# A change to a kernel

A Trainium2 kernel in Tile. Each change is traced through the code before it is run; then its result is given, and at the end why.

## The inputs

From the reference program:

~~~python
D_MODEL = 1024
BATCH = 1
SEQ = 256
DEPTH = 1
BRANCH_W = D_MODEL // 2
POOL_WINDOWS = (2, 4, 8, 16)
N_POOL_GROUPS = len(POOL_WINDOWS)
POOL_GROUP_W = BRANCH_W // N_POOL_GROUPS
DILATED_GROUPS = ((128, 1), (512, 4), (2048, 16))
N_ATT_GROUPS = len(DILATED_GROUPS)
HEAD_DIM = 64
HEADS_PER_GROUP = BRANCH_W // HEAD_DIM
N_ATT_HEADS = N_ATT_GROUPS * HEADS_PER_GROUP
QKV_W = N_ATT_HEADS * HEAD_DIM
Q_BLOCK = 128
NUM_BUCKETS = 32
MAX_DISTANCE = 1024
IN_W = 2 * BRANCH_W + 3 * QKV_W + BRANCH_W + 2 * D_MODEL
RMS_EPS = 1e-6
NEG_INF = -1e30
DEPTH_2 = 2
N_MIXERS = 2
N_CONV_LAYERS = (DEPTH_2 + N_MIXERS - 1) // N_MIXERS
N_ATTN_LAYERS = DEPTH_2 // N_MIXERS
CONV_WIDTH = 3
N_HEADS = 16
N_KV_HEADS = 4
HEAD_DIM_2 = D_MODEL // N_HEADS
GROUP = N_HEADS // N_KV_HEADS
WINDOW = 128
BLOCK = 128
NEG_INF_2 = -1e30
N_BUCKETS = 32
MAX_DISTANCE_2 = 128
PEER_HEADS = 8
N_KEYS = 128
N_EXPERTS = N_KEYS * N_KEYS
PEER_TOPK = 16
QUERY_DIM = 256
SUB_DIM = QUERY_DIM // 2
def setup_inputs(seed=0):
    out = dict(first_inputs(seed))
    for name, value in second_inputs(seed + 1).items():
        if name != "x":
            out[name + "_2"] = value
    return out
def setup_inputs(seed=0):
    import zlib
    import numpy as np
    out = dict(_drawn_inputs(seed))
    spreads = {}
    factors = {'b_gate': 8.0,
     'attn_norm_g_2': 8.0,
     'attn_sink_2': 8.0,
     'rel_bias_2': 8.0,
     'ffn_norm_g_2': 8.0,
     'peer_w_q_2': 3.716,
     'peer_subkeys_2': 3.732,
     'peer_u_2': 4.127,
     'peer_v_2': 3.7,
     'final_norm_g_2': 2.873}
    for name, (base, spread) in spreads.items():
        noise = np.random.default_rng([zlib.crc32(name.encode()), seed]).standard_normal(out[name].shape)
        drawn = base * np.exp(spread * noise) if base else spread * noise
        out[name] = __import__('jax').numpy.asarray(drawn.astype(out[name].dtype))
    for name, factor in factors.items():
        out[name] = (out[name] * factor).astype(out[name].dtype)
    return out
~~~

## The kernel

This version passes the check below. Parts that the changes do not touch are left out, as marked.

~~~python
from contextlib import ExitStack
import numpy as np
import concourse.bass as bass
import concourse.tile as tile
from concourse import mybir
from concourse._compat import with_exitstack
from concourse.masks import make_identity
F32 = mybir.dt.float32
F32R = mybir.dt.float32r
BF16 = mybir.dt.bfloat16
U32 = mybir.dt.uint32
AF = mybir.ActivationFunctionType
OP = mybir.AluOpType
AX = mybir.AxisListType
PSUM = bass.MemoryType.PSUM
T, D, P = 256, 1024, 128
# ... lines 17 to 25 stand in the diff
]
@with_exitstack
def two_blocks(ctx: ExitStack, tc: tile.TileContext, io, out):
    nc = tc.nc
    V, S, G, PE, SY = nc.vector, nc.scalar, nc.gpsimd, nc.tensor, nc.sync
    const = ctx.enter_context(tc.tile_pool(name="const", bufs=1))
    stream = ctx.enter_context(tc.tile_pool(name="stream", bufs=1))
    small = ctx.enter_context(tc.tile_pool(name="small", bufs=2))
    p_mm = ctx.enter_context(tc.tile_pool(name="p_mm", bufs=2, space=PSUM))
    p_tr = ctx.enter_context(tc.tile_pool(name="p_tr", bufs=2, space=PSUM))
    p_acc = ctx.enter_context(tc.tile_pool(name="p_acc", bufs=4, space=PSUM))
    def bank(which, name):
        return which.tile([P, 512], F32, tag="b", name=name)
# ... lines 39 to 45 stand in the diff
    G.iota(iota_f, pattern=[[1, P]], base=0, channel_multiplier=0,
           allow_small_or_imprecise_dtypes=True)
# ... lines 48 to 69 stand in the diff
        S.copy(out=hi, in_=raw)
        on_pool = pool_share and count[0] % pool_share == 0
        (G if on_pool else V).tensor_tensor(out=lo, in0=raw, in1=hi.bitcast(F32), op=OP.subtract)
        return hi, lo
    def products(ps, pairs, first, last):
        n = len(pairs)
        for i, ((ah, al), (bh, bl)) in enumerate(pairs):
            PE.matmul(out=ps, lhsT=ah, rhs=bh, start=first and i == 0, stop=False)
            PE.matmul(out=ps, lhsT=ah, rhs=bl, start=False, stop=False)
            PE.matmul(out=ps, lhsT=al, rhs=bh, start=False, stop=last and i == n - 1)
    def dense_t(src, acts, pool_share=0):
        ah, al = acts
        hi, lo = split(fetch(src), pool_share)
        ps = bank(p_mm, "mm")[:, :T]
# ... lines 84 to 126 stand in the diff
        hi = pool.tile([P, n], F32R, tag=tag + "h", name=tag + "h", bufs=bufs)
        lo = pool.tile([P, n], F32R, tag=tag + "l", name=tag + "l", bufs=bufs)
        S.copy(out=hi, in_=src)
        V.tensor_tensor(out=lo, in0=src, in1=hi.bitcast(F32), op=OP.subtract)
        return hi, lo
    def transpose_p(pool, pieces, name):
        t = pool.tile([P, len(pieces) * P], F32, tag=name, name=name)
        for i in range(0, len(pieces), 4):
            n = min(4, len(pieces) - i)
            ps = bank(p_acc, "tr")
            for m in range(n):
                PE.transpose(ps[:, m * P:(m + 1) * P], pieces[i + m], ident)
            dst = t[:, i * P:(i + n) * P]
            if (i // 4) % 2 == 0:
                S.copy(out=dst, in_=ps[:, :n * P])
            else:
# ... lines 143 to 152 stand in the diff
            pool_scale = b1.tile([P, 4], F32, name="pool_scale")
            SY.dma_start(out=pool_scale, in_=io["pool_scale"])
# ... lines 155 to 173 stand in the diff
                    for kk in range(2):
                        k = 2 * c + kk
                        s = slice(kk * 512, (kk + 1) * 512)
                        for a in range(2):
                            products(acc[a], [((acts[0][:, k, a * P:(a + 1) * P],
                                                acts[1][:, k, a * P:(a + 1) * P]),
# ... lines 180 to 241 stand in the diff
                w = 1
                nxt = w2.tile([P, n], F32, tag="win", name="win")
                V.tensor_tensor(out=nxt[:, 1:n], in0=cur[:, 1:n], in1=cur[:, 0:n - 1], op=OP.add)
                cur, lo, hi = nxt, 1, n
                while w < half:
                    nxt = w2.tile([P, n], F32, tag="win", name="win")
# ... lines 248 to 254 stand in the diff
                PE.matmul(out=ps, lhsT=w_pool[:, g], rhs=pooled, start=True, stop=True)
                y = w2.tile([P, T], F32, tag="y", name="y")
# ... lines 257 to 300 stand in the diff
                S.copy(out=gb, in_=dense_t(io["conv_w_in"][n], acts))
                gc = w2.tile([P, T], F32, tag="gc", name="gc")
                S.copy(out=gc, in_=dense_t(io["conv_w_in"][8 + n], acts))
                pr = w2.tile([P, T + 2], F32, tag="pr", name="pr")
                V.memset(pr[:, 0:1], 0.0)
                V.memset(pr[:, T + 1:T + 2], 0.0)
                V.tensor_tensor(out=pr[:, 1:T + 1], in0=dense_t(io["conv_w_in"][16 + n], acts),
                                in1=gc, op=OP.mult)
                y = w2.tile([P, T], F32, tag="y", name="y")
                V.tensor_scalar(y, pr[:, 0:T], taps[:, 0, n:n + 1], None, op0=OP.mult)
                for w in (1, 2):
                    V.scalar_tensor_tensor(out=y, in0=pr[:, w:w + T], scalar=taps[:, w, n:n + 1],
                                           in1=y, op0=OP.mult, op1=OP.add)
# ... lines 314 to 324 stand in the diff
            bias = b1.tile([P, 16, 384], F32, name="bias2")
# ... lines 326 to 332 stand in the diff
            for n in range(2):
                S.copy(out=k_t[:, n], in_=dense_t(io["attn_w_qk"][8 + n], acts))
            acc = [bank(p_acc, "acc")[:, :256] for _ in range(2)]
            for c in range(2):
                hi, lo = split(fetch(io["attn_w_v"][c]))
                for kk in range(4):
                    k = 4 * c + kk
                    s = slice(kk * 256, (kk + 1) * 256)
                    for a in range(2):
                        products(acc[a], [((acts[0][:, k, a * P:(a + 1) * P],
                                            acts[1][:, k, a * P:(a + 1) * P]),
# ... lines 344 to 396 stand in the diff
                two = es1.enter_context(tc.tile_pool(name="two", bufs=2))
                sv = [one.tile([P, 16, 16], F32, name=f"sv{a}") for a in range(2)]
                si = [one.tile([P, 16, 16], U32, name=f"si{a}") for a in range(2)]
                for n in range(16):
# ... lines 401 to 407 stand in the diff
                    for a in range(2):
                        PE.matmul(out=sc[:, a * P:(a + 1) * P], lhsT=q[:, a * P:(a + 1) * P],
                                  rhs=sk[:, n % 2], start=True, stop=True)
                    for a in range(2):
                        s = sc[:, a * P:(a + 1) * P]
                        rest = two.tile([P, P], F32, tag="rest", name="rest")
                        V.max(out=sv[a][:, n, 0:8], in_=s)
                        V.max_index(out=si[a][:, n, 0:8], in_max=sv[a][:, n, 0:8], in_values=s)
                        V.match_replace(out=rest, in_to_replace=sv[a][:, n, 0:8], in_values=s,
                                        imm_value=LOWEST)
                        V.max(out=sv[a][:, n, 8:16], in_=rest)
                        V.max_index(out=si[a][:, n, 8:16], in_max=sv[a][:, n, 8:16], in_values=rest)
                ij = one.tile([P, 2, T], BF16, name="ij")
                gt = [one.tile([P, T], BF16, name=f"gt{i}") for i in range(3)]
                state = {}
                def candidates(a, part):
                    c = one.tile([P, 4, 112], F32, tag="cand", name="cand")
                    v4 = sv[a].rearrange("q (h p) k -> q h p k", p=2)[:, 4 * part:4 * part + 4]
                    for a0, na, nb, c0 in ((0, 4, 16, 0), (4, 12, 4, 64)):
                        V.tensor_tensor(
                            out=c[:, :, c0:c0 + na * nb].rearrange("q h (a b) -> q h a b", b=nb),
                            in0=v4[:, :, 0, a0:a0 + na].unsqueeze(3).to_broadcast([P, 4, na, nb]),
                            in1=v4[:, :, 1, 0:nb].unsqueeze(2).to_broadcast([P, 4, na, nb]),
                            op=OP.add)
# ... lines 432 to 436 left out
                def best(a, h):
                    c, tv, pos = state["c"][:, h % 4], state["tv"][:, h], state["pos"][:, h]
                    rest = two.tile([P, 112], F32, tag="rest", name="rest")
# ... lines 440 to 504 left out
                def scatter(tg, done):
# ... lines 506 to 519 left out
                    dst = X[:, tg].rearrange("p i t -> p t i")
# ... lines 521 to 526 left out
                for a in range(2):
                    for part in range(2):
                        jobs.append(lambda a=a, part=part: candidates(a, part))
                        jobs += [lambda a=a, h=h: best(a, h) for h in range(4 * part, 4 * part + 4)]
                    jobs.append(lambda a=a: (ranks(a), weights(a)))
                    jobs += [lambda a=a, s=s, p=p: keys(a, s, p) for s in range(2) for p in range(2)]
                    jobs.append(lambda a=a: turn(a))
                J1 = 40
                at = {}
                for i, job in enumerate(jobs):
                    at.setdefault(i * J1 // len(jobs), []).append(job)
                for tg in range(64):
                    at.setdefault(J1 + tg * (P - J1) // 64, []).append(tg)
                ready = 0
                for i in range(P):
                    for job in at.get(i, []):
# ... lines 543 to 547 left out
                    ps = dense_t(io["peer_u"][l, i], acts, 4).rearrange("p (g t) -> p g t", t=4)
                    if ready:
                        h = two.tile([P, 64, 4], F32, tag="h", name="h")
                        S.activation(out=h[:, :ready], in_=ps[:, :ready], func=AF.Gelu)
                        V.tensor_tensor(out=X[:, :ready, i], in0=X[:, :ready, i], in1=h[:, :ready],
                                        op=OP.mult)
                    if ready < 64:
# ... lines 555 to 561 stand in the diff
                    lo = va.tile([P, T], F32R, tag="al", name="al")
                    S.copy(out=hi.rearrange("p (g t) -> p g t", t=4), in_=src)
# ... lines 564 to 582 stand in the diff
    gqa_mixer()
    peer(1)
    finish()
def _bucket(rel, n_buckets, max_distance):
    f = np.float32
    half = n_buckets // 2
    exact = half // 2
    n = np.abs(rel)
    nf = np.maximum(n, 1).astype(f)
    large = exact + (np.log(nf / f(exact)) / f(np.log(max_distance / exact))
                     * f(half - exact)).astype(np.int32)
    large = np.minimum(large, half - 1)
    return np.where(rel > 0, half, 0) + np.where(n < exact, n, large)
def _layout(a):
    f = np.float32
    def cols(w, n0, n1):
        return w[:, n0:n1].reshape(-1, P, (n1 - n0) // P, P).transpose(2, 1, 0, 3).reshape(
            (n1 - n0) // P, P, -1)
# ... lines 601 to 607 stand in the diff
    o["b_gate"] = per_partition(a["b_gate"][0].reshape(-1))
    rel = (np.arange(384) - P)[None, :] - np.arange(P)[:, None]
    bias = np.empty((P, 8, 3, 384), f)
    for g, (n_side, dil) in enumerate(((64, 1), (64, 4), (64, 16))):
        ok = (rel % dil == 0) & (np.abs(rel) <= n_side * dil)
        t = a["rel_bias"][_bucket(rel, 32, 1024)][:, :, 8 * g:8 * g + 8].transpose(0, 2, 1)
        bias[:, :, g] = np.where(ok[:, None, :], t, f(NEG))
    o["bias_1"] = bias
    t = a["rel_bias_2"][_bucket(rel, 32, 128)].transpose(0, 2, 1)
    o["bias_2"] = np.where((np.abs(rel) <= 128)[:, None, :], t, f(NEG))
    o["w_pool"] = a["w_pool"][0].transpose(1, 0, 2)
    o["pool_scale"] = per_partition(a["pool_scale"][0])
    pos = np.arange(T)
    inv = []
    for win in (2, 4, 8, 16):
# ... lines 623 to 645 stand in the diff
    o["peer_v"] = a["peer_v_2"]
    o["final_g"] = a["final_norm_g_2"]
    return {n: np.ascontiguousarray(o[n]) for n in NAMES}
def kernel(**inputs):
    import concourse.bacc as _bacc
    from concourse.bass_utils import run_bass_kernel_spmd as _run
    laid = _layout({n: np.asarray(v) for n, v in inputs.items()})
    nc = _bacc.Bacc("TRN2", target_bir_lowering=False, num_devices=1,
                    dynamic_dma_scratch_size=1024)
    io, arrays = {}, {}
    for n, v in laid.items():
        arrays[f"in_{n}_dram"] = v
        io[n] = nc.dram_tensor(f"in_{n}_dram", v.shape, mybir.dt.from_np(v.dtype),
                               kind="ExternalInput").ap()
    out = nc.dram_tensor("out_0_dram", (1, T, D), F32, kind="ExternalOutput").ap()
    with tile.TileContext(nc) as tc:
        two_blocks(tc, io, out)
    r = _run(nc, [arrays], core_ids=[0])
    return r.results[0]["out_0_dram"]
~~~

## The check

Each version is built for the chip and then run in the instruction-level simulator with its race detector on. The run must end, and the outputs must be finite and agree with the reference within bounds. A version can fail by a data race, a semaphore race, a deadlock, NaN or inf, wrong values, a read of memory that it has not written, or a refusal by the build. The simulator fills memory that was never written with NaN and refuses most reads of bytes that still belong to an earlier tile. Tile gives a tile its slot at its first write; tiles of one tag take their slots in the order in which the code first writes them, while other ready work may be reordered; a deadlock over slots is found when the kernel is built. The race detector takes semaphore waits and drains, with what follows from them, as order. Queue order serves between TensorE's matmuls and transposes, except in the row-tile case below; on another engine it does not order a compute instruction's write after an earlier compute instruction's read, whatever the distance. It also counts as data races, when nothing orders them, two engines on one PSUM bank and 32-partition quadrant, reads included; two matmuls from different row tiles of one tiling mode into one bank and quadrant; and two Pool instructions in which different Q7 cores both read or both write the same 16 partitions, the cores being counted from each operand's start partition. A wait on an engine's compute instruction covers its earlier compute instructions. Most reads of SBUF or PSUM bytes last written under another tensor's name are refused, padding included.

## Change 1, to the kernel above

~~~diff
--- before.py
+++ after.py
@@ -17,9 +17,10 @@
 EPS = 1e-6
 NEG = -1e30
 LOWEST = -3.0e38
+AHEAD = 200
 NAMES = [
     "x", "norm_gain", "w_qk", "w_v", "w_rest", "b_gate", "bias_1", "w_pool", "pool_scale",
-    "inv_count", "w_proj_a", "w_proj_b", "w_out", "final_gain",
+    "inv_count", "w_proj", "w_out", "final_gain",
     "conv_g", "conv_w_in", "conv_w", "conv_w_out",
     "attn_g", "attn_w_qk", "attn_w_v", "attn_sink", "attn_w_o", "bias_2",
     "ffn_g", "peer_w_q", "peer_subkeys", "peer_u", "peer_v", "final_g",
@@ -39,7 +40,9 @@
     ident = const.tile([P, P], F32, name="ident")
     make_identity(nc, ident)
     x = const.tile([P, 2, D], F32, name="x")
-    SY.dma_start(out=x, in_=io["x"].rearrange("(a p) d -> p a d", p=P))
+    sums = [const.tile([P, 2], F32, name=f"ss{a}") for a in range(2)]
+    for a in range(2):
+        (SY, S)[a].dma_start(out=x[:, a], in_=io["x"][a * P:(a + 1) * P])
     xh = const.tile([P, 8, T], F32R, name="xh")
     xl = const.tile([P, 8, T], F32R, name="xl")
     iota_f = const.tile([P, P], BF16, name="iota_f")
@@ -48,22 +51,15 @@
     iota_4 = const.tile([P, P, 4], BF16, name="iota_4")
     G.iota(iota_4, pattern=[[1, P], [0, 4]], base=0, channel_multiplier=0,
            allow_small_or_imprecise_dtypes=True)
-    eps = const.tile([P, 1], F32, name="eps")
-    V.memset(eps, EPS)
-    def param(name, shape):
-        t = const.tile(shape, F32, name="c_" + name)
-        SY.dma_start(out=t, in_=io[name])
-        return t
-    norm_gain = param("norm_gain", [P, 8])
-    conv_g = param("conv_g", [P, 8])
-    attn_g = param("attn_g", [P, 8])
-    ffn_g = param("ffn_g", [P, 2, 8])
     count = [0]
     def fetch(src):
         raw = stream.tile([P, D], F32, tag="raw", name="raw", bufs=4)
         SY.dma_start(out=raw, in_=src)
         return raw
     def split(raw, pool_share=0):
+        with tc.high_priority(offset=AHEAD):
+            return split_now(raw, pool_share)
+    def split_now(raw, pool_share):
         count[0] += 1
         hi = stream.tile([P, D], F32R, tag="hi", name="hi", bufs=2)
         lo = stream.tile([P, D], F32R, tag="lo", name="lo", bufs=2)
@@ -84,43 +80,75 @@
         products(ps, [((hi[:, k * P:(k + 1) * P], lo[:, k * P:(k + 1) * P]), (ah[:, k], al[:, k]))
                       for k in range(8)], True, True)
         return ps
-    def rows_into(acc, act, wt, first, last):
-        (ah, al), (hi, lo) = act, wt
-        for a in range(2):
-            for w, (l, r) in enumerate(((ah, hi), (ah, lo), (al, hi))):
-                for half in range(2):
-                    PE.matmul(out=acc[a][half], lhsT=l[:, a * P:(a + 1) * P],
-                              rhs=r[:, half * 512:(half + 1) * 512],
-                              start=first and w == 0, stop=last and w == 2)
+    def rows_into(acc, n, tile_of, skew=2):
+        late = []
+        def row(i, a, act, wt):
+            (ah, al), (hi, lo) = act, wt
+            s = slice(a * P, (a + 1) * P)
+            for half in range(2):
+                d = slice(half * 512, (half + 1) * 512)
+                for w, (l, r) in enumerate(((ah, hi), (ah, lo), (al, hi))):
+                    PE.matmul(out=acc[a][half], lhsT=l[:, s], rhs=r[:, d],
+                              start=i == 0 and w == 0, stop=i == n - 1 and w == 2)
+        for i in range(n):
+            act, wt = tile_of(i)
+            row(i, 0, act, wt)
+            if i < n - skew:
+                row(i, 1, act, wt)
+            else:
+                late.append((i, act, wt))
+        for i, act, wt in late:
+            row(i, 1, act, wt)
     def accumulators():
         return [[bank(p_acc, "acc") for _ in range(2)] for _ in range(2)]
+    def sum_squares(a, half):
+        k = 4 * a + 2 * half
+        S.activation(out=xl[:, k:k + 2].rearrange("p k t -> p (k t)"),
+                     in_=x[:, a, half * 512:(half + 1) * 512], func=AF.Square,
+                     accum_out=sums[a][:, half:half + 1])
     def add_to_x(acc):
         for a in range(2):
             for half in range(2):
                 s = slice(half * 512, (half + 1) * 512)
                 V.tensor_tensor(out=x[:, a, s], in0=acc[a][half], in1=x[:, a, s], op=OP.add)
-    def inverse_rms(a, scratch):
-        ss = small.tile([P, 1], F32, tag="ss", name="ss")
-        S.activation(out=scratch, in_=x[:, a], func=AF.Square, accum_out=ss)
+                sum_squares(a, half)
+    def inverse_rms(a):
+        ss = sums[a]
+        m = small.tile([P, 1], F32, tag="ms", name="ms")
+        V.tensor_tensor(out=m, in0=ss[:, 0:1], in1=ss[:, 1:2], op=OP.add)
+        V.tensor_scalar(m, m, 1.0 / D, EPS, op0=OP.mult, op1=OP.add)
+        i = small.tile([P, 1], U32, tag="ri", name="ri")
+        V.tensor_scalar(i, m.bitcast(U32), 1, None, op0=OP.logical_shift_right)
         r = small.tile([P, 1], F32, tag="r", name="r")
-        S.activation(out=r, in_=ss, func=AF.Sqrt, bias=eps, scale=1.0 / D)
-        V.reciprocal(out=r, in_=r)
+        V.tensor_scalar(r.bitcast(U32), i, -1.0, float(0x5F3759DF), op0=OP.mult, op1=OP.add)
+        V.tensor_scalar(m, m, -0.5, None, op0=OP.mult)
+        t = small.tile([P, 1], F32, tag="rt", name="rt")
+        for _ in range(3):
+            V.tensor_tensor(out=t, in0=r, in1=r, op=OP.mult)
+            V.tensor_tensor(out=t, in0=t, in1=m, op=OP.mult)
+            V.scalar_tensor_tensor(out=r, in0=t, scalar=1.5, in1=r, op0=OP.add, op1=OP.mult)
         return r
-    def norm_t(gain):
+    def spread(pool, src, tag="spread"):
+        t = pool.tile([P, D], F32, tag=tag, name="spread", bufs=None if tag == "p_t" else 1)
+        SY.dma_start(out=t, in_=src.partition_broadcast(P))
+        return t
+    def norm_t(gain_src):
         with tc.tile_pool(name="nrm", bufs=2) as nrm:
-            xs = []
+            gain = spread(nrm, gain_src)
             for a in range(2):
                 xn = nrm.tile([P, D], F32, tag="xn", name="xn")
-                r = inverse_rms(a, xn)
-                V.tensor_scalar(xn, x[:, a], r, None, op0=OP.mult)
-                xs.append(xn)
-            for k in range(8):
-                ps = bank(p_acc, "tr")[:, :T]
-                for a in range(2):
-                    PE.transpose(ps[:, a * P:(a + 1) * P], xs[a][:, k * P:(k + 1) * P], ident)
-                S.activation(out=xh[:, k], in_=ps, func=AF.Copy, scale=gain[:, k:k + 1])
-                V.scalar_tensor_tensor(out=xl[:, k], in0=ps, scalar=gain[:, k:k + 1],
-                                       in1=xh[:, k].bitcast(F32), op0=OP.mult, op1=OP.subtract)
+                V.scalar_tensor_tensor(out=xn, in0=x[:, a], scalar=inverse_rms(a), in1=gain,
+                                       op0=OP.mult, op1=OP.mult)
+                for q in range(2):
+                    ps = bank(p_mm if a else p_tr, "tr")
+                    for k in range(4):
+                        c = (4 * q + k) * P
+                        PE.transpose(ps[:, k * P:(k + 1) * P], xn[:, c:c + P], ident)
+                    ps = ps.rearrange("p (k t) -> p k t", k=4)
+                    hi = xh[:, 4 * q:4 * q + 4, a * P:(a + 1) * P]
+                    lo = xl[:, 4 * q:4 * q + 4, a * P:(a + 1) * P]
+                    S.copy(out=hi, in_=ps)
+                    V.tensor_tensor(out=lo, in0=ps, in1=hi.bitcast(F32), op=OP.subtract)
         return xh, xl
     def split_act(pool, src, tag, bufs=1):
         n = src.shape[-1]
@@ -143,10 +171,10 @@
                 V.tensor_copy(out=dst, in_=ps[:, :n * P])
         return t
     def first_block():
+        acts = norm_t(io["norm_gain"])
         with ExitStack() as es:
             b1 = es.enter_context(tc.tile_pool(name="b1", bufs=1))
             w2 = es.enter_context(tc.tile_pool(name="w2", bufs=2))
-            acts = norm_t(norm_gain)
             bias = b1.tile([P, 8, 3, 384], F32, name="bias")
             w_pool = b1.tile([P, 4, P], F32, name="w_pool")
             SY.dma_start(out=w_pool, in_=io["w_pool"])
@@ -155,19 +183,15 @@
             b_gate = b1.tile([P, 16], F32, name="b_gate")
             SY.dma_start(out=b_gate, in_=io["b_gate"])
             inv_count = b1.tile([P, 4, T], F32, name="inv_count")
-            q_t = b1.tile([P, 12, T], F32, name="q_t")
-            k_t = b1.tile([P, 12, T], F32, name="k_t")
+            q_t = [b1.tile([P, 3, T], F32, name=f"q_t{i}") for i in range(4)]
+            k_t = [b1.tile([P, 3, T], F32, name=f"k_t{i}") for i in range(4)]
             v_n = b1.tile([P, 2, 3, 512], F32, name="v_n")
-            for n in range(12):
-                ps = dense_t(io["w_qk"][n], acts)
-                S.activation(out=q_t[:, n], in_=ps, func=AF.Copy, scale=0.125)
-                if n == 0:
-                    SY.dma_start(out=bias, in_=io["bias_1"])
-                    SY.dma_start(out=inv_count, in_=io["inv_count"].partition_broadcast(P))
-            for n in range(12):
-                ps = dense_t(io["w_qk"][12 + n], acts)
-                S.copy(out=k_t[:, n], in_=ps)
-            for g in range(3):
+            rz = b1.tile([P, 2, 8], F32, name="rz")
+            u = b1.tile([P, 4, T + 16], F32, name="u")
+            V.memset(u, 0.0)
+            gate_a = b1.tile([P, 4, T], F32, name="gate_a")
+            gate_b = b1.tile([P, 4, T], F32, name="gate_b")
+            def values(g):
                 acc = [bank(p_acc, "acc") for _ in range(2)]
                 for c in range(4):
                     hi, lo = split(fetch(io["w_v"][g, c]))
@@ -180,62 +204,70 @@
                                                (hi[:, s], lo[:, s]))], k == 0, k == 7)
                 for a in range(2):
                     S.copy(out=v_n[:, a, g], in_=acc[a])
-            att = b1.tile([P, 4, T], F32, name="att")
+            def qk(hp, g):
+                n = g * 4 + hp
+                S.activation(out=q_t[hp][:, g], in_=dense_t(io["w_qk"][n], acts), func=AF.Copy,
+                             scale=0.125)
+                S.copy(out=k_t[hp][:, g], in_=dense_t(io["w_qk"][12 + n], acts))
+            def rest(n):
+                ps = dense_t(io["w_rest"][n], acts)
+                dst = u[:, n, 8:8 + T] if n < 4 else (gate_a, gate_b)[n // 4 - 1][:, n % 4]
+                S.copy(out=dst, in_=ps)
             def attend(h):
                 o = 64 * (h % 2)
                 pr = []
                 for a in range(2):
-                    s = w2.tile([P, 3, T], F32, tag="s", name="s")
-                    for lo_g, hi_g in ((0, 2), (2, 3)):
+                    s = w2.tile([P, 3, T], F32, tag="s", name="s", bufs=4)
+                    m = small.tile([P, 2], F32, tag="m", name="m")
+                    for i, (lo_g, hi_g) in enumerate(((0, 2), (2, 3))):
                         ng = hi_g - lo_g
                         ps = bank(p_acc, "sc")[:, :ng * T].rearrange("p (g t) -> p g t", g=ng)
                         for g in range(lo_g, hi_g):
-                            n = g * 4 + h // 2
-                            PE.matmul(out=ps[:, g - lo_g], lhsT=q_t[o:o + 64, n, a * P:(a + 1) * P],
-                                      rhs=k_t[o:o + 64, n], start=True, stop=True)
-                        V.tensor_tensor(out=s[:, lo_g:hi_g], in0=ps,
-                                        in1=bias[:, h, lo_g:hi_g, P - a * P:P - a * P + T], op=OP.add)
+                            PE.matmul(out=ps[:, g - lo_g], lhsT=q_t[h // 2][o:o + 64, g, a * P:(a + 1) * P],
+                                      rhs=k_t[h // 2][o:o + 64, g], start=True, stop=True)
+                        V.tensor_tensor_reduce(
+                            out=s[:, lo_g:hi_g], in0=ps,
+                            in1=bias[:, h, lo_g:hi_g, P - a * P:P - a * P + T], op0=OP.add,
+                            op1=OP.max, scale=1.0, scalar=m[:, 0:1] if i else LOWEST,
+                            accum_out=m[:, i:i + 1])
+                    V.tensor_scalar(m[:, 0:1], m[:, 1:2], -1.0, None, op0=OP.mult)
                     s2 = s.rearrange("p g t -> p (g t)")
-                    m = small.tile([P, 1], F32, tag="m", name="m")
-                    V.tensor_reduce(out=m, in_=s2, axis=AX.X, op=OP.max, negate=True)
-                    z = small.tile([P, 1], F32, tag="z", name="z")
-                    S.activation(out=s2, in_=s2, func=AF.Exp, bias=m, accum_out=z)
-                    V.reciprocal(out=z, in_=z)
-                    V.tensor_scalar(s2, s2, z, None, op0=OP.mult)
+                    S.activation(out=s2, in_=s2, func=AF.Exp, bias=m[:, 0:1],
+                                 accum_out=rz[:, a, h:h + 1])
                     pr.append(s)
-                p_t = transpose_p(w2, [pr[a][:, g, c * P:(c + 1) * P]
-                                       for g in range(3) for c in range(2) for a in range(2)], "p_t")
-                return p_t
-            def weighted(h, p_t, ps):
-                o = 64 * (h % 2)
-                for i in range(6):
-                    PE.matmul(out=ps[o:o + 64, :T], lhsT=v_n[:, i % 2, i // 2, h * 64:(h + 1) * 64],
-                              rhs=p_t[:, i * T:(i + 1) * T], start=i == 0, stop=i == 5)
-            for hp in range(4):
-                ps = bank(p_tr, "pv")
-                for h in (2 * hp, 2 * hp + 1):
-                    weighted(h, attend(h), ps)
-                S.copy(out=att[:, hp], in_=ps[:, :T])
-            u = b1.tile([P, 4, T + 16], F32, name="u")
-            V.memset(u, 0.0)
-            gate_a = b1.tile([P, 4, T], F32, name="gate_a")
-            gate_b = b1.tile([P, 4, T], F32, name="gate_b")
-            gates = b1.tile([P, 16, T], F32, name="gates")
-            for n in range(28):
-                ps = dense_t(io["w_rest"][n], acts)
-                if n < 4:
-                    S.copy(out=u[:, n, 8:8 + T], in_=ps)
-                elif n < 8:
-                    S.copy(out=gate_a[:, n - 4], in_=ps)
-                elif n < 12:
-                    S.copy(out=gate_b[:, n - 8], in_=ps)
-                else:
-                    S.activation(out=gates[:, n - 12], in_=ps, func=AF.Identity,
-                                 bias=b_gate[:, n - 12:n - 11])
+                return transpose_p(w2, [pr[a][:, g, c * P:(c + 1) * P]
+                                        for g in range(3) for c in range(2) for a in range(2)], "p_t")
+            def weighted(h, p_t, pv):
+                for a in range(2):
+                    for i in range(6):
+                        PE.matmul(out=pv[a][:, h * 64:(h + 1) * 64],
+                                  lhsT=p_t[:, i * T + a * P:i * T + (a + 1) * P],
+                                  rhs=v_n[:, i % 2, i // 2, h * 64:(h + 1) * 64],
+                                  start=i == 0, stop=i == 5)
+            ya, yb = [], []
+            for g in range(3):
+                qk(0, g)
+            SY.dma_start(out=bias, in_=io["bias_1"])
+            SY.dma_start(out=inv_count, in_=io["inv_count"].partition_broadcast(P))
+            for g in range(3):
+                values(g)
+            todo = [lambda hp=hp, g=g: qk(hp, g) for hp in range(1, 4) for g in range(3)]
+            todo += [lambda n=n: rest(n) for n in range(12)]
+            pv = [bank(p_tr, "pv") for _ in range(2)]
+            for h in range(8):
+                weighted(h, attend(h), pv)
+                for _ in range(min(len(todo), 2 if h < 6 and h % 2 == 0 else 1 if h < 6 else 5)):
+                    todo.pop(0)()
+            while todo:
+                todo.pop(0)()
+            att = b1.tile([P, 2, 8, 64], F32, name="att")
+            for a in range(2):
+                V.reciprocal(out=rz[:, a], in_=rz[:, a])
+                V.tensor_tensor(out=att[:, a], in0=pv[a].rearrange("p (h d) -> p h d", h=8),
+                                in1=rz[:, a].unsqueeze(2).to_broadcast([P, 8, 64]), op=OP.mult)
             S.activation(out=gate_a, in_=gate_a, func=AF.Silu)
             S.activation(out=gate_b, in_=gate_b, func=AF.Silu)
-            ya = []
-            for g in range(4):
+            def pool_branch(g):
                 half = 1 << g
                 n = T + 16
                 cur = u[:, g]
@@ -248,7 +280,7 @@
                     V.tensor_tensor(out=nxt[:, lo + w:hi - w], in0=cur[:, lo:hi - 2 * w],
                                     in1=cur[:, lo + 2 * w:hi], op=OP.add)
                     cur, lo, hi, w = nxt, lo + w, hi - w, 2 * w
-                pooled = w2.tile([P, T], F32, tag="pooled", name="pooled")
+                pooled = w2.tile([P, T], F32, tag="mg", name="pooled")
                 V.tensor_tensor(out=pooled, in0=cur[:, 8:8 + T], in1=inv_count[:, g], op=OP.mult)
                 V.tensor_tensor(out=pooled, in0=pooled, in1=u[:, g, 8:8 + T], op=OP.subtract)
                 ps = bank(p_tr, "mix")[:, :T]
@@ -257,44 +289,65 @@
                 V.scalar_tensor_tensor(out=y, in0=ps, scalar=pool_scale[:, g:g + 1], in1=gate_a[:, g],
                                        op0=OP.mult, op1=OP.mult)
                 ya.append(split_act(b1, y, f"ya{g}"))
-            yb = []
+            def att_branch(m):
+                y = w2.tile([P, T], F32, tag="y", name="y")
+                ps = bank(p_tr, "at")[:, :T]
+                for a in range(2):
+                    PE.transpose(ps[:, a * P:(a + 1) * P],
+                                 att[:, a, 2 * m:2 * m + 2].rearrange("p h d -> p (h d)"), ident)
+                V.tensor_tensor(out=y, in0=ps, in1=gate_b[:, m], op=OP.mult)
+                yb.append(split_act(b1, y, f"yb{m}"))
+            gates = {}
+            def gate(n, i):
+                c = 8 * i + n
+                gt = w2.tile([P, T], F32, tag=f"gt{i}", name=f"gt{i}")
+                S.activation(out=gt, in_=dense_t(io["w_rest"][12 + c], acts), func=AF.Sigmoid,
+                             bias=b_gate[:, c:c + 1])
+                gates[n, i] = gt
+            def merge(n):
+                hi, lo = split(fetch(io["w_proj"][n]))
+                parts = []
+                for i, act in enumerate((ya, yb)):
+                    y = w2.tile([P, T], F32, tag=("y", "mg")[i], name="y")
+                    ps = bank(p_tr, "pj")[:, :T]
+                    products(ps, [((hi[:, c:c + P], lo[:, c:c + P]), act[k])
+                                  for k, c in enumerate(range(512 * i, 512 * i + 512, P))], True, True)
+                    V.tensor_tensor(out=y, in0=ps, in1=gates[n, i], op=OP.mult)
+                    parts.append(y)
+                V.tensor_tensor(out=parts[0], in0=parts[0], in1=parts[1], op=OP.add)
+                return split_act(b1, parts[0], f"mt{n}")
+            gate(0, 0)
+            gate(0, 1)
+            for g in range(4):
+                pool_branch(g)
+            gate(1, 0)
+            gate(1, 1)
             for m in range(4):
-                y = w2.tile([P, T], F32, tag="y", name="y")
-                V.tensor_tensor(out=y, in0=att[:, m], in1=gate_b[:, m], op=OP.mult)
-                yb.append(split_act(b1, y, f"yb{m}"))
-            S.activation(out=gates, in_=gates, func=AF.Sigmoid)
+                att_branch(m)
+            merged = [merge(0)]
+            def merged_rows(n):
+                if n < 6:
+                    gate(n + 2, 0)
+                    gate(n + 2, 1)
+                if n < 7:
+                    merged.append(merge(n + 1))
+                return merged[n], split(fetch(io["w_out"][n * P:(n + 1) * P]))
             acc = accumulators()
-            for c in range(4):
-                wa = split(fetch(io["w_proj_a"][c]))
-                wb = split(fetch(io["w_proj_b"][c]))
-                for nn in range(2):
-                    n = 2 * c + nn
-                    y = w2.tile([P, T], F32, tag="y", name="y")
-                    mg = w2.tile([P, T], F32, tag="mg", name="mg")
-                    for i, (wt, act) in enumerate(((wa, ya), (wb, yb))):
-                        ps = bank(p_mm, "mm")[:, :T]
-                        products(ps, [((wt[0][:, nn * 512 + k * P:nn * 512 + (k + 1) * P],
-                                        wt[1][:, nn * 512 + k * P:nn * 512 + (k + 1) * P]), act[k])
-                                      for k in range(4)], True, True)
-                        V.tensor_tensor(out=(y, mg)[i], in0=ps, in1=gates[:, 8 * i + n], op=OP.mult)
-                    V.tensor_tensor(out=mg, in0=mg, in1=y, op=OP.add)
-                    act = split_act(w2, mg, "mt", bufs=2)
-                    rows_into(acc, act, split(fetch(io["w_out"][n * P:(n + 1) * P])), n == 0, n == 7)
+            rows_into(acc, 8, merged_rows)
             add_to_x(acc)
-            gain = w2.tile([P, D], F32, tag="p_t", name="gain")
-            SY.dma_start(out=gain, in_=io["final_gain"].partition_broadcast(P))
+            gain = spread(w2, io["final_gain"], "p_t")
             for a in range(2):
-                scratch = w2.tile([P, D], F32, tag="p_t", name="sq")
-                r = inverse_rms(a, scratch)
-                V.scalar_tensor_tensor(out=x[:, a], in0=x[:, a], scalar=r, in1=gain,
+                V.scalar_tensor_tensor(out=x[:, a], in0=x[:, a], scalar=inverse_rms(a), in1=gain,
                                        op0=OP.mult, op1=OP.mult)
+                for half in range(2):
+                    sum_squares(a, half)
     def conv_mixer():
+        acts = norm_t(io["conv_g"])
         with ExitStack() as es:
             cv = es.enter_context(tc.tile_pool(name="cv", bufs=1))
             w2 = es.enter_context(tc.tile_pool(name="cw", bufs=3))
             taps = cv.tile([P, 3, 8], F32, name="taps")
             SY.dma_start(out=taps, in_=io["conv_w"])
-            acts = norm_t(conv_g)
             outs = []
             for n in range(8):
                 gb = w2.tile([P, T], F32, tag="gb", name="gb")
@@ -314,11 +367,10 @@
                 V.tensor_tensor(out=y, in0=y, in1=gb, op=OP.mult)
                 outs.append(split_act(cv, y, f"o{n}"))
             acc = accumulators()
-            for n in range(8):
-                rows_into(acc, outs[n], split(fetch(io["conv_w_out"][n * P:(n + 1) * P])),
-                          n == 0, n == 7)
+            rows_into(acc, 8, lambda n: (outs[n], split(fetch(io["conv_w_out"][n * P:(n + 1) * P]))))
             add_to_x(acc)
     def gqa_mixer():
+        acts = norm_t(io["attn_g"])
         with ExitStack() as es:
             b1 = es.enter_context(tc.tile_pool(name="ga", bufs=1))
             w2 = es.enter_context(tc.tile_pool(name="gw", bufs=2))
@@ -326,7 +378,6 @@
             SY.dma_start(out=bias, in_=io["bias_2"])
             sink = b1.tile([P, 16], F32, name="sink")
             SY.dma_start(out=sink, in_=io["attn_sink"].partition_broadcast(P))
-            acts = norm_t(attn_g)
             k_t = b1.tile([P, 2, T], F32, name="k2_t")
             q_t = b1.tile([P, 8, T], F32, name="q2_t")
             v_n = b1.tile([P, 2, 256], F32, name="v2_n")
@@ -344,53 +395,93 @@
                                            (hi[:, s], lo[:, s]))], k == 0, k == 7)
             for a in range(2):
                 S.copy(out=v_n[:, a], in_=acc[a])
-            outs = []
+            nm = b1.tile([P, 2, 16], F32, name="nm")
+            z = b1.tile([P, 2, 16], F32, name="z")
+            zs = b1.tile([P, 2, 16], F32, name="zs")
+            zh = b1.tile([P, 8, T], F32R, name="zh")
+            zl = b1.tile([P, 8, T], F32R, name="zl")
+            def pair(n, a, pv):
+                m, g = n // 4, n % 4
+                pr = w2.tile([P, 2, T], F32, tag="s2", name="s2", bufs=4)
+                ps = bank(p_acc, "sc").rearrange("p (e t) -> p e t", e=2)
+                for e in range(2):
+                    o = 64 * e
+                    PE.matmul(out=ps[:, e], lhsT=q_t[o:o + 64, n, a * P:(a + 1) * P],
+                              rhs=k_t[o:o + 64, m], start=True, stop=True)
+                for e in range(2):
+                    h = 4 * (2 * m + e) + g
+                    V.tensor_tensor_reduce(
+                        out=pr[:, e], in0=ps[:, e], in1=bias[:, h, P - a * P:P - a * P + T],
+                        op0=OP.add, op1=OP.max, scale=1.0, scalar=sink[:, h:h + 1],
+                        accum_out=nm[:, a, h:h + 1])
+                h0 = 8 * m + g
+                both = nm[:, a, h0:h0 + 5:4]
+                V.tensor_scalar(both, both, -1.0, None, op0=OP.mult)
+                for e in range(2):
+                    h = h0 + 4 * e
+                    S.activation(out=pr[:, e], in_=pr[:, e], func=AF.Exp, bias=nm[:, a, h:h + 1],
+                                 accum_out=z[:, a, h:h + 1])
+                p_t = transpose_p(w2, [pr[:, e, c * P:(c + 1) * P]
+                                       for e in range(2) for c in range(2)], "p2_t")
+                for e in range(2):
+                    h, kv = h0 + 4 * e, 2 * m + e
+                    for c in range(2):
+                        PE.matmul(out=pv[m][:, (h % 8) * 64:(h % 8 + 1) * 64],
+                                  lhsT=p_t[:, (2 * e + c) * P:(2 * e + c + 1) * P],
+                                  rhs=v_n[:, c, kv * 64:(kv + 1) * 64],
+                                  start=c == 0, stop=c == 1)
+            def heads_out(a, pv):
+                V.tensor_tensor(out=zs[:, a], in0=nm[:, a], in1=sink, op=OP.add)
+                S.activation(out=zs[:, a], in_=zs[:, a], func=AF.Exp)
+                V.tensor_tensor(out=z[:, a], in0=z[:, a], in1=zs[:, a], op=OP.add)
+                V.reciprocal(out=z[:, a], in_=z[:, a])
+                for m in range(2):
+                    att = w2.tile([P, 8, 64], F32, tag="att", name="att")
+                    V.tensor_tensor(out=att, in0=pv[m].rearrange("p (h d) -> p h d", h=8),
+                                    in1=z[:, a, 8 * m:8 * m + 8].unsqueeze(2).to_broadcast([P, 8, 64]),
+                                    op=OP.mult)
+                    att = att.rearrange("p h d -> p (h d)")
+                    ps = bank(p_acc, "tr")
+                    for i in range(4):
+                        PE.transpose(ps[:, i * P:(i + 1) * P], att[:, i * P:(i + 1) * P], ident)
+                    ps = ps.rearrange("p (k t) -> p k t", k=4)
+                    hi = zh[:, 4 * m:4 * m + 4, a * P:(a + 1) * P]
+                    S.copy(out=hi, in_=ps)
+                    V.tensor_tensor(out=zl[:, 4 * m:4 * m + 4, a * P:(a + 1) * P], in0=ps,
+                                    in1=hi.bitcast(F32), op=OP.subtract)
+            acc = [None, None]
+            w_o = []
+            def row(n, a):
+                hi, lo = w_o[n]
+                s = slice(a * P, (a + 1) * P)
+                for half in range(2):
+                    d = slice(half * 512, (half + 1) * 512)
+                    for w, (p, r) in enumerate(((zh, hi), (zh, lo), (zl, hi))):
+                        PE.matmul(out=acc[a][half], lhsT=p[:, n, s], rhs=r[:, d],
+                                  start=n == 0 and w == 0, stop=n == 7 and w == 2)
+            pv = [bank(p_tr, "pv") for _ in range(2)]
             for n in range(8):
                 S.activation(out=q_t[:, n], in_=dense_t(io["attn_w_qk"][n], acts), func=AF.Copy,
                              scale=0.125)
-                kv, g = n // 4, n % 4
-                pv = bank(p_tr, "pv")
-                for e in range(2):
-                    o = 64 * e
-                    h = (2 * kv + e) * 4 + g
-                    pr = w2.tile([P, 2, T], F32, tag="s2", name="s2")
-                    ps = bank(p_acc, "sc").rearrange("p (a t) -> p a t", a=2)
-                    for a in range(2):
-                        PE.matmul(out=ps[:, a], lhsT=q_t[o:o + 64, n, a * P:(a + 1) * P],
-                                  rhs=k_t[o:o + 64, kv], start=True, stop=True)
-                        V.tensor_tensor(out=pr[:, a], in0=ps[:, a],
-                                        in1=bias[:, h, P - a * P:P - a * P + T], op=OP.add)
-                    m = small.tile([P, 2], F32, tag="m2", name="m2")
-                    V.tensor_reduce(out=m, in_=pr, axis=AX.X, op=OP.max)
-                    V.tensor_scalar(m, m, sink[:, h:h + 1], -1.0, op0=OP.max, op1=OP.mult)
-                    z = small.tile([P, 2], F32, tag="z2", name="z2")
-                    zs = small.tile([P, 2], F32, tag="zs", name="zs")
-                    for a in range(2):
-                        S.activation(out=pr[:, a], in_=pr[:, a], func=AF.Exp, bias=m[:, a:a + 1],
-                                     accum_out=z[:, a:a + 1])
-                    S.activation(out=zs, in_=m, func=AF.Exp, bias=sink[:, h:h + 1])
-                    V.tensor_tensor(out=z, in0=z, in1=zs, op=OP.add)
-                    V.reciprocal(out=z, in_=z)
-                    for a in range(2):
-                        V.tensor_scalar(pr[:, a], pr[:, a], z[:, a:a + 1], None, op0=OP.mult)
-                    p_t = transpose_p(w2, [pr[:, a, c * P:(c + 1) * P]
-                                           for c in range(2) for a in range(2)], "p2_t")
-                    for c in range(2):
-                        PE.matmul(out=pv[o:o + 64, :T],
-                                  lhsT=v_n[:, c, (2 * kv + e) * 64:(2 * kv + e + 1) * 64],
-                                  rhs=p_t[:, c * T:(c + 1) * T], start=c == 0, stop=c == 1)
-                y = w2.tile([P, T], F32, tag="y2", name="y2")
-                V.tensor_copy(out=y, in_=pv[:, :T])
-                outs.append(split_act(b1, y, f"z{n}"))
-            acc = accumulators()
+                if n:
+                    pair(n - 1, 0, pv)
+            pair(7, 0, pv)
+            heads_out(0, pv)
+            pv = [bank(p_tr, "pv") for _ in range(2)]
+            acc[0] = [bank(p_acc, "acc") for _ in range(2)]
             for n in range(8):
-                rows_into(acc, outs[n], split(fetch(io["attn_w_o"][n * P:(n + 1) * P])),
-                          n == 0, n == 7)
+                pair(n, 1, pv)
+                w_o.append(split_act(b1, fetch(io["attn_w_o"][n * P:(n + 1) * P]), f"wo{n}"))
+                row(n, 0)
+            heads_out(1, pv)
+            acc[1] = [bank(p_acc, "acc") for _ in range(2)]
+            for n in range(8):
+                row(n, 1)
             add_to_x(acc)
     def peer(l):
+        acts = norm_t(io["ffn_g"][l])
         with ExitStack() as es:
             big = es.enter_context(tc.tile_pool(name="big", bufs=1))
-            acts = norm_t(ffn_g[:, l])
             X = big.tile([P, 64, P, 4], F32, name="X")
             with ExitStack() as es1:
                 one = es1.enter_context(tc.tile_pool(name="one", bufs=1))
@@ -401,7 +492,7 @@
                     if n % 2 == 0:
                         sk = two.tile([P, 2, P], F32, tag="sk", name="sk")
                         SY.dma_start(out=sk, in_=io["peer_subkeys"][l][:, n:n + 2])
-                    ps = dense_t(io["peer_w_q"][l, n], acts)
+                    ps = dense_t(io["peer_w_q"][l, n], acts, 2)
                     q = two.tile([P, T], F32, tag="q", name="q")
                     S.copy(out=q, in_=ps)
                     sc = bank(p_acc, "sc")
@@ -555,7 +646,7 @@
                         S.activation(out=X[:, ready:, i], in_=ps[:, ready:], func=AF.Gelu)
             with tc.tile_pool(name="va", bufs=2) as va:
                 acc = accumulators()
-                for i in range(P):
+                def chosen(i):
                     wt = split(fetch(io["peer_v"][l, i * P:(i + 1) * P]))
                     src = X[:, :, i]
                     hi = va.tile([P, T], F32R, tag="ah", name="ah")
@@ -564,19 +655,21 @@
                     V.tensor_tensor(out=lo.rearrange("p (g t) -> p g t", t=4), in0=src,
                                     in1=hi.bitcast(F32).rearrange("p (g t) -> p g t", t=4),
                                     op=OP.subtract)
-                    rows_into(acc, (hi, lo), wt, i == 0, i == P - 1)
+                    return (hi, lo), wt
+                rows_into(acc, P, chosen)
                 add_to_x(acc)
     def finish():
         with tc.tile_pool(name="fin", bufs=1) as fin:
-            gain = fin.tile([P, D], F32, name="gain2")
-            SY.dma_start(out=gain, in_=io["final_g"].partition_broadcast(P))
+            gain = spread(fin, io["final_g"])
             dst = out.rearrange("b (a p) d -> p (b a) d", p=P)
             for a in range(2):
                 y = fin.tile([P, D], F32, name=f"y{a}")
-                r = inverse_rms(a, y)
-                V.scalar_tensor_tensor(out=y, in0=x[:, a], scalar=r, in1=gain,
+                V.scalar_tensor_tensor(out=y, in0=x[:, a], scalar=inverse_rms(a), in1=gain,
                                        op0=OP.mult, op1=OP.mult)
                 (SY if a else S).dma_start(out=dst[:, a], in_=y)
+    for a in range(2):
+        for half in range(2):
+            sum_squares(a, half)
     first_block()
     conv_mixer()
     peer(0)
@@ -601,7 +694,7 @@
     def per_partition(v):
         return v.reshape(-1, P).T
     w = a["w_in"][0]
-    o = {"x": a["x"][0], "norm_gain": per_partition(a["norm_gain"][0])}
+    o = {"x": a["x"][0], "norm_gain": a["norm_gain"][0]}
     o["w_qk"] = np.concatenate([cols(w, 1024, 2560), cols(w, 2560, 4096)])
     o["w_v"] = w[:, 4096:5632].reshape(4, 2, P, 3, 512).transpose(3, 0, 2, 1, 4).reshape(3, 4, P, D)
     o["w_rest"] = np.concatenate([cols(w, 0, 1024), cols(w, 5632, 8192)])
@@ -623,23 +716,23 @@
         n = np.minimum(pos + win // 2 - 1, T - 1) - np.maximum(pos - win // 2, 0) + 1
         inv.append(f(1.0) / n.astype(f))
     o["inv_count"] = np.stack(inv).astype(f)
-    for n in ("w_proj_a", "w_proj_b"):
-        o[n] = a[n][0].reshape(4, P, 4, 2, P).transpose(2, 1, 3, 0, 4).reshape(4, P, D)
+    o["w_proj"] = np.stack([a[n][0].reshape(4, P, 8, P).transpose(2, 1, 0, 3)
+                            for n in ("w_proj_a", "w_proj_b")], 2).reshape(8, P, D)
     o["w_out"] = a["w_out"][0]
     o["final_gain"] = a["final_gain"]
-    o["conv_g"] = per_partition(a["conv_norm_g_2"][0])
+    o["conv_g"] = a["conv_norm_g_2"][0]
     o["conv_w_in"] = cols(a["conv_w_in_2"][0], 0, 3072)
     o["conv_w"] = a["conv_w_2"][0].reshape(3, 8, P).transpose(2, 0, 1)
     o["conv_w_out"] = a["conv_w_out_2"][0]
-    o["attn_g"] = per_partition(a["attn_norm_g_2"][0])
+    o["attn_g"] = a["attn_norm_g_2"][0]
     w = a["attn_w_qkv_2"][0]
     perm = np.concatenate([np.arange(64) + 64 * ((2 * m + e) * 4 + g)
                            for m in range(2) for g in range(4) for e in range(2)])
     o["attn_w_qk"] = np.concatenate([cols(w[:, perm], 0, 1024), cols(w, 1024, 1280)])
     o["attn_w_v"] = w[:, 1280:].reshape(2, 4, P, 256).transpose(0, 2, 1, 3).reshape(2, P, D)
     o["attn_sink"] = a["attn_sink_2"][0]
-    o["attn_w_o"] = a["attn_w_o_2"][0][perm]
-    o["ffn_g"] = a["ffn_norm_g_2"].reshape(2, 8, P).transpose(2, 0, 1)
+    o["attn_w_o"] = a["attn_w_o_2"][0]
+    o["ffn_g"] = a["ffn_norm_g_2"]
     o["peer_w_q"] = np.stack([cols(m, 0, 2048) for m in a["peer_w_q_2"]])
     o["peer_subkeys"] = a["peer_subkeys_2"].reshape(2, 16, P, P).transpose(0, 3, 1, 2)
     o["peer_u"] = a["peer_u_2"].reshape(2, P, P, 8, P).transpose(0, 1, 4, 3, 2).reshape(2, P, P, D)
~~~

### Trace

1. Hunks in order.
- `AHEAD`, merged `w_proj` input.
- `sums[a]` [P,2]; `x` loaded by two DMAs on SY and S.
- `eps` and `param` gains removed; `split` raised in priority.
- `rows_into` takes a callback with `skew=2`. `sum_squares` uses `xl` as scratch. `inverse_rms` becomes a Newton iteration on V. `norm_t` uses banks of `p_mm` and `p_tr`.
- `first_block`: `norm_t` moved up; per-pair `q_t`/`k_t`; `rz`; `tensor_tensor_reduce`; `pv` held in both `p_tr` slots; `pooled` shares tag "mg"; `gate`, `merge`, `merged_rows`.
- `conv_mixer`: new `rows_into` call.
- `gqa_mixer`: `pair`, `heads_out`, `row`; `zh`, `zl`, `wo{n}` in `b1`; `acc[0]` held during `pair`.
- `peer`: `pool_share` 2 on `peer_w_q`; `chosen`.
- `finish`: `spread`; first `sum_squares` calls.
- `_layout`: flat gains, `w_proj`, unpermuted `attn_w_o`.

2. `sum_squares`. With k = 0, 2, 4, 6, `xl[:, k:k + 2]` is 512 elements and matches the 512 columns of `x`. Is `sums` current at every `inverse_rms`? It is written before `first_block`, in each `add_to_x`, and after the final-gain rewrite of `x`. The scratch write to `xl` follows its last matmul readers in program order, and `norm_t` then rewrites every `lo` slice. An activation writing F32R already exists as `S.copy(out=hi, ...)`.

3. `inverse_rms`. The shift runs U32 to U32. The next line computes -i + 0x5F3759DF in fp32, near 1e9, so it rounds to about 128 units in the low mantissa of the seed. Three steps r·(1.5 − 0.5·m·r²) follow, with `m` already scaled by −0.5. A 3.5% seed error goes to 2e-3, 5e-6, then rounding level. Whether the builder accepts these dtypes the Trainium skill does not say.

4. `norm_t`. For a=0 two "b" slots of `p_tr` are used and for a=1 two of `p_mm`. Each bank receives four 128-column transposes, 512 columns in all. `xh[:, 4q:4q+4, aP:(a+1)P]` is covered for all q and a. S and V read the same bank, but V's `in1=hi.bitcast(F32)` puts it after the S copy.

5. Skewed `rows_into`, n=8. For i=6 and 7 the a=1 rows are deferred, so `wt` of 6 and 7 stay live, which is exactly the two slots of "hi"/"lo". In `merged_rows(6)` the split order is `w_proj[7]`, then `w_out[6]`. `merged_rows(7)` makes no merge, only `w_out[7]`, which takes the slot `w_proj[7]` freed. In `peer`, `va` with bufs=2 holds i=126 and 127. Each accumulator bank has one group, with `start` at i=0, w=0.

6. `gate` slots, 2 per tag. `gates[n + 2]` is written while n+1 is live. `merge(n)` has already been traced by then, so its slot frees. "y" and "mg" are each freed by the add and `split_act`. No cycle forms.

7. First-block `attend`. `ps[:, g - lo_g]` takes two matmuls per bank, both with the same `o`, so they come from one row tile. `m[:, 0]` seeds the second reduce and is then overwritten with −`m[:, 1]`. `weighted` writes `pv[a]` columns 64h. Its six-matmul groups run one after another, so a later `start` clears only the bits of finished groups. `p_t` index i·256 + a·128 with i = 2g + c matches `v_n[:, i % 2, i // 2]`. The todo list has 21 jobs. After h=0,1 three are done (hp=1), after h=3 six, after h=5 nine, so each `q_t[h // 2]` is written before use. While `pv` holds `p_tr`, the jobs use only `p_mm` and `p_acc`.

8. First-block space per partition. `b1`: bias 36864, w_pool 2048, inv_count 4096, q/k 24576, v_n 12288, u 4352, gates 8192, att 4096, ya/yb 16384, mt 16384, small tiles about 200, total about 129500. `w2`: s 12288, p_t 12288, win 2176, y/mg/gt0/gt1 8192, total 34944. const: 512 + 8192 + 16384 + 256 + 1024 + 64 = 26432. stream 32768; small under 1024. The sum is about 224700 against 229376 less the 1024 scratch, or 228352. It fits by roughly 3.6 KB. `nrm` (12288) closes before `b1` opens.

9. `gqa_mixer` space. bias 24576, k/q 10240, v 2048, zh/zl 16384, wo 65536, `w2` 8192 + 4096 + 4096. With 59200 resident the sum is about 195000, well inside the limit.

10. `gqa_mixer` slots. `acc[0]` holds 2 of the 4 `p_acc` slots while `pair` cycles "sc" and "tr" through the other 2. "sc" is freed by the reduces before "tr" is needed. `acc[1]` is first written after `heads_out(1)`, whose "tr" tiles come earlier in tag order. The second `pv` pair waits on `heads_out(0)`, traced earlier. No slot cycle appears.

11. Score matmuls in `pair`. `ps = bank(p_acc, "sc").rearrange("p (e t) -> p e t", e=2)` is one 2 KiB bank. For e=0, `lhsT=q_t[0:64, n, ...]` and `rhs=k_t[0:64, m]` write columns 0–255 on 128 partitions. For e=1, `q_t[64:128, ...]` and `k_t[64:128, m]` write columns 256–511 on the same partitions. The Trainium skill ("TensorE: Matmul & The Clock Gate") states that the row tile follows the operands' start partition. These are therefore K=64 tiles at rows 0 and 64, in the same tiling mode.

12. Does anything order the two? They are adjacent in `for e in range(2)`. Their columns are disjoint, so there is no data dependency, and both reduces come in the following loop. The Trainium skill ("PSUM — Partial Sum Buffer") states that different row tiles may not access one bank at once, whatever the columns. The check grants queue order between TensorE's matmuls and transposes "except in the row-tile case below". The old code allocated a bank inside the e loop with one `o` for both writes, and a V read stood between them; both safeguards are gone. If both matmuls issue back to back, no wait separates them. Another instruction scheduled between them gives only queue order, unless it carries a wait that covers the first. This occurs at `pair(0, 0, pv)` and in all 16 calls.

13. Remaining values. h = 8m + 4e + g, `nm[:, a, h0:h0 + 5:4]` selects h0 and h0+4, and `pv[m]` column (h % 8)·64 gives natural head order. That matches the unpermuted `attn_w_o`. `zs` = exp(sink − max). `w_proj[n]` column 512i + 128k agrees with `merge`. With `pool_share` 2, the G subtract reads SBUF tiles only, all starting at partition 0.

14. Weighing. Slots, space and indices close. Builder acceptance of `tensor_tensor_reduce` and the U32 steps remains possible as an earlier stop, but the printed lines show no violation. The unordered row-tile pair in `pair` follows from the printed lines. The forecast is that the build succeeds and the race detector reports a PSUM bank conflict between the e=0 and e=1 score matmuls at the first `pair` call.

Verdict before the run: it fails with a data race (chance of passing: 7 in 100).

### Result

The version failed with a data race.

~~~text
PsumBankConflict: PSUM bank conflict (core 0): PE WRITE(sc_14338) and the earlier PE WRITE(sc_14338) both use PSUM bank 6, partitions 0-31, and nothing orders them: the earlier instruction is PE instruction #9379 and engine PE is only synchronized with PE instructions through #9354. PSUM collision: two Tensor Engine matmuls from different row tiles (stationary operands at SBUF partitions 0 and 64, tiling mode 64x128) write the same PSUM bank quadrant (partitions 0-127 and 0-127) without ordering. The PE array runs different row tiles of one tiling mode concurrently; on trn2 this is NRT error 1004 (PSUM_COLLISION) at 4 or more fp32 columns per matmul and silently wrong sums at 1-2 columns.
Prior Instruction I-14339 :  PE Matmult wait:S[Activation_49]>=990 out=[dt.float32@sc_14338_set:[[512, 128], [1, 256]]] in=[dt.float32@k2_t_14135_set:[[512, 64], [1, 256]], dt.float32@q2_t_14136_set:[[2048, 64], [1, 128]]] start_tensor_calc=True stop_tensor_calc=True tile_size=(64, 128) tile_position=(0, 0) 
Current Instruction I-14340 :  PE Matmult out=[dt.float32@sc_14338_set+256:[[512, 128], [1, 256]]] in=[dt.float32@k2_t_14135_set+32768:[[512, 64], [1, 256]], dt.float32@q2_t_14136_set+131072:[[2048, 64], [1, 128]]] start_tensor_calc=True stop_tensor_calc=True tile_size=(64, 128) tile_position=(64, 0)  update:S[PE_49]+=2
~~~

## Trying a fix

Steps 11 and 12 found this fault: I-14339 and I-14340 are the e=0 and e=1 score matmuls into `sc_14338`, bank 6, at tile positions (0, 0) and (64, 0), and PE is synchronized only through #9354. Each row tile needs its own bank.

~~~diff
--- before.py
+++ after.py
@@ -404,13 +404,13 @@
                 m, g = n // 4, n % 4
                 pr = w2.tile([P, 2, T], F32, tag="s2", name="s2", bufs=4)
-                ps = bank(p_acc, "sc").rearrange("p (e t) -> p e t", e=2)
+                ps = [bank(p_acc, "sc")[:, :T] for _ in range(2)]
                 for e in range(2):
                     o = 64 * e
-                    PE.matmul(out=ps[:, e], lhsT=q_t[o:o + 64, n, a * P:(a + 1) * P],
+                    PE.matmul(out=ps[e], lhsT=q_t[o:o + 64, n, a * P:(a + 1) * P],
                               rhs=k_t[o:o + 64, m], start=True, stop=True)
                 for e in range(2):
                     h = 4 * (2 * m + e) + g
                     V.tensor_tensor_reduce(
-                        out=pr[:, e], in0=ps[:, e], in1=bias[:, h, P - a * P:P - a * P + T],
+                        out=pr[:, e], in0=ps[e], in1=bias[:, h, P - a * P:P - a * P + T],
                         op0=OP.add, op1=OP.max, scale=1.0, scalar=sink[:, h:h + 1],
                         accum_out=nm[:, a, h:h + 1])
~~~

Two live tiles never share a bank, and a reused slot waits for its reader, so the row tiles no longer meet. The new risk is a slot count: with `acc[0]` holding two of four `p_acc` slots, the two "sc" tiles take the rest. Both reduces free them before "tr" is written, so no cycle forms. PSUM size and values stay as they were. What remains is a later fault in `heads_out`, `row` or the final values. Chance of passing: 88 in 100.

The patched version passed the check.

The clean run confirms that separate banks close the collision and that the slot order with `acc[0]` held builds; it was a simulator run, not one on a chip. The patch cures the fault, adds no wait between the two score matmuls and keeps the change whole. It gives up a free `p_acc` slot: "sc" now takes two per `pair`, both of those left beside `acc[0]`. The printed code shows no other PSUM tile that takes matmuls from different row tiles.

## Why change 1 failed

The rule is in the message and in the Trainium skill ("PSUM — Partial Sum Buffer"): different row tiles of one tiling mode may not write one bank and quadrant at once, whatever the columns. Before the change, `ps = bank(p_acc, "sc")` stood inside the `e` loop, so both writes to a bank shared one `o` and one row tile, where queue order suffices. A chip would be harmed too: at 256 fp32 columns per matmul, that page reports error 1004.

The trace in hindsight. Steps 11 and 12 decided it, and the message confirms their operands and columns. Step 7's "two matmuls per bank" is too wide: it holds for the range `(0, 2)`, while the bank of `(2, 3)` takes one matmul, which changes nothing there. Step 8's sums recount to about 129500, 34944 and 26432, all from printed lines, but the limit is inferred from `dynamic_dma_scratch_size=1024`; the build settles that the space fits. The build also settles the doubts of steps 3 and 14 about the U32 operations and `tensor_tensor_reduce`, and the pass of the patched version bears out the slot, index and Newton checks in the simulator. The message does not name the call, but `q2_t` with no free-dimension offset means n = 0 and a = 0, which only `pair(0, 0, pv)` has, as step 14 forecast. No second fault showed once this one was mended.

To carry over. When a change packs the outputs of several matmuls that each use only some of the array's rows, such as these K=64 ones, into one PSUM tile, compare the start partitions of their `lhsT` and `rhs`. Where matmuls from different row tiles of one tiling mode would write the same bank and quadrant, give them separate banks, or a wait or an explicit drain that orders them, since disjoint columns and queue order do not protect them.
